# A change to a kernel

A Trainium2 kernel in raw Bass. Each change is traced through the code before it is run; then its result is given, and at the end why.

## The inputs

From the reference program:

~~~python
D_MODEL = 1024
BATCH = 1
SEQ = 1024
DEPTH = 1
GLA_HEADS = 4
GLA_DK = D_MODEL // 2 // GLA_HEADS
GLA_DV = D_MODEL // GLA_HEADS
GLA_RANK = 16
GLA_TAU = 16.0
GLA_CHUNK = 64
CONV_WIDTH = D_MODEL
CONV_K = 3
N_EXPERTS = 32
TOP_K = 4
D_FF = D_MODEL
SWIGLU_LIMIT = 7.0
SWIGLU_ALPHA = 1.702
EPS = 1e-6
QK_W = GLA_HEADS * GLA_DK
V_W = GLA_HEADS * GLA_DV
SPLITS = (QK_W, QK_W, V_W, V_W, GLA_RANK, CONV_WIDTH, CONV_WIDTH, CONV_WIDTH, D_MODEL, D_MODEL)
IN_PROJ_W = sum(SPLITS)
kernel_name = "hybrid_gla_shortconv_moe_block"
_drawn_inputs = setup_inputs
def setup_inputs(seed: int = 0) -> dict:
    key = jax.random.key(seed)
    ks = jax.random.split(key, 20)
    f32 = jnp.float32
    L, D, E, F = DEPTH, D_MODEL, N_EXPERTS, D_FF
    def nrm(k, shape, scale):
        return jax.random.normal(k, shape, f32) * scale
    return {
        "x": nrm(ks[0], (BATCH, SEQ, D), 1.0),
        "g_mix": 1.0 + nrm(ks[1], (L, D), 0.02),
        "w_in": nrm(ks[2], (L, D, IN_PROJ_W), D ** -0.5),
        "w_alpha_up": nrm(ks[3], (L, GLA_RANK, QK_W), GLA_RANK ** -0.5),
        "b_alpha": nrm(ks[4], (L, QK_W), 0.1),
        "g_gla": 1.0 + nrm(ks[5], (L, GLA_HEADS, GLA_DV), 0.02),
        "w_conv": nrm(ks[6], (L, CONV_K, CONV_WIDTH), CONV_K ** -0.5),
        "w_branch_a": nrm(ks[7], (L, V_W, D), V_W ** -0.5),
        "w_branch_b": nrm(ks[8], (L, CONV_WIDTH, D), CONV_WIDTH ** -0.5),
        "w_out": nrm(ks[9], (L, D, D), D ** -0.5),
        "g_ffn": 1.0 + nrm(ks[10], (L, D), 0.02),
        "w_router": nrm(ks[11], (L, D, E), D ** -0.5),
        "b_router": nrm(ks[12], (L, E), 0.01),
        "w_gate_up": nrm(ks[13], (L, E, D, 2 * F), D ** -0.5),
        "b_gate_up": nrm(ks[14], (L, E, 2 * F), 0.02),
        "w_down": nrm(ks[15], (L, E, F, D), F ** -0.5),
        "b_down": nrm(ks[16], (L, E, D), 0.02),
        "g_final": 1.0 + nrm(ks[17], (D,), 0.02),
    }
def setup_inputs(seed=0):
    import zlib
    import numpy as np
    out = dict(_drawn_inputs(seed))
    spreads = {}
    factors = {'b_gate_up': 5.851, 'b_down': 6.732, 'g_final': 2.873}
    for name, (base, spread) in spreads.items():
        noise = np.random.default_rng([zlib.crc32(name.encode()), seed]).standard_normal(out[name].shape)
        drawn = base * np.exp(spread * noise) if base else spread * noise
        out[name] = __import__('jax').numpy.asarray(drawn.astype(out[name].dtype))
    for name, factor in factors.items():
        out[name] = (out[name] * factor).astype(out[name].dtype)
    return out
~~~

## The kernel

This version passes the check below. Parts that the changes do not touch are left out, as marked.

~~~python
import math
from contextlib import ExitStack
import numpy as np
import concourse.bass as bass
from concourse import mybir
F32 = mybir.dt.float32
F32R = mybir.dt.float32r
BF16 = mybir.dt.bfloat16
I32 = mybir.dt.int32
U32 = mybir.dt.uint32
ALU = mybir.AluOpType
ACT = mybir.ActivationFunctionType
AX = mybir.AxisListType
P = 128
D = 1024
S = 1024
KT = D // P
TT = S // P
HEADS = 4
DK = D // 2 // HEADS
DV = D // HEADS
RANK = 16
# ... lines 23 to 25 left out
E = 32
TOP_K = 4
# ... lines 28 to 43 left out
NP = 256
PANELS = D // NP
BPP = NP // P
HALF = S // 2
RB = 4
NG = 4
SPILL = P // NG
# ... lines 51 to 54 left out
XROWS = S + P
NW = 512
MP = 12
GU = 8
WS = 4
RS = 12
OPEN = 8
ORDER = [(m, 0) for m in range(4, 10)] + [(m, 1) for m in range(4)] + [(10, 0), (11, 0)]
TAIL = (0, 1, 2, 3, 4, 5, 10, 11)
ROOM = 3 * S // 2
OWN = -(-S // SUPER)
FEWEST = -(-S * TOP_K // SUPER) - 1
HT = 3
# ... lines 68 to 74 left out
SEVENS = len(SEVEN_ORDER)
STREAMED = 8 * PANELS
# ... lines 77 to 82 stand in the diff
    return m - 2 if m > SEVEN * (SEVENS - 1) else m - 4
def low_rows(group):
    return slice(P // NG * group, P // NG * group + RANK)
def f32(ap):
    return ap.bitcast(F32)
def panel_view(w):
    return w.rearrange("(k p) n -> p k n", p=P)
def product(pe, out, left_hi, left_lo, right_hi, right_lo, first=True, last=True, kts=range(KT)):
    kts = list(kts)
    for k in kts:
        pe.matmul(out, left_hi(k), right_hi(k), start=first and k == kts[0], stop=False,
                  skip_group_check=True)
        pe.matmul(out, left_hi(k), right_lo(k), start=False, stop=False, skip_group_check=True)
        mm = pe.matmul(out, left_lo(k), right_hi(k), start=False, stop=last and k == kts[-1],
                       skip_group_check=True)
# ... lines 98 to 107 left out
class Ring:
    def __init__(self, nc, ctx, at):
        self.raw, self.lo, end = twins_at(nc, "ring_raw", [P, 2, KT, NP], at)
# ... lines 111 to 116 left out
    def load_half(self, sp, n, view, col, half):
        to = self.raw[:, n % 2].rearrange("p k n -> p (k n)").rearrange("p (k n) -> p k n", n=2 * NP)
# ... lines 119 to 138 left out
        both = self.hi[:, slot // 2].rearrange("p k n -> p (k n)")
# ... lines 140 to 158 left out
def norm_and_transpose(nc, x, g_mix, w_in, w_alpha_up, b_alpha, cst, h_hi, h_lo, alpha_lr, v, w_up, b_up, up_loaded,
                       ring, spare):
    w_view = panel_view(w_in)
    with ExitStack() as ctx:
        def sb(name, shape, dt=F32):
            return ctx.enter_context(nc.sbuf_tensor(f"n_{name}", shape, dt))
        def sem(name):
            return ctx.enter_context(nc.semaphore(f"n_{name}"))
# ... lines 167 to 171 left out
        low = sb("low", [P, TT, RANK])
# ... lines 173 to 175 left out
        turned = [ctx.enter_context(nc.psum_tensor(f"n_turned{s}", [P, D], F32)) for s in range(2)]
        p_low = [ctx.enter_context(nc.psum_tensor(f"n_low{h}", [P, HALF], F32)) for h in range(2)]
# ... lines 178 to 186 left out
        squared, rooted, inverted = sem("squared"), sem("rooted"), sem("inverted")
# ... lines 188 to 222 left out
            def step(ins):
                nonlocal n
                n += 1
                ins.then_inc(made, 1)
                pool.wait_ge(made, n)
# ... lines 228 to 241 left out
            step(pool.tensor_copy(cst["iota"][:, :], iota_i[:, :]))
# ... lines 243 to 247 left out
                step(pool.tensor_scalar(cst["base"][held_by, :], cst["part"][held_by, :],
                                        float(-E * quarter), None, ALU.add))
# ... lines 250 to 252 left out
            def root(i):
                act.wait_ge(x_loaded[i], 16)
                if i:
                    act.wait_ge(squared, i)
                act.activation(junk, xt[:, i], ACT.Square,
                               accum_out=stat[:, 0, i:i + 1]).then_inc(squared, 1)
                act.wait_ge(squared, i + 1)
                act.activation(stat[:, 1, i:i + 1], stat[:, 0, i:i + 1], ACT.Sqrt, bias=cst["eps"][:, :],
                               scale=1.0 / D).then_inc(rooted, 1)
# ... lines 262 to 311 left out
            def norm(i):
                dve.wait_ge(rooted, i + 1)
                dve.reciprocal(stat[:, 2, i:i + 1], stat[:, 1, i:i + 1]).then_inc(inverted, 1)
                dve.wait_ge(inverted, i + 1)
                if i == 0:
                    for a, signal in ((0, half_normed), (1, normed)):
                        c = slice(a * HALF, (a + 1) * HALF)
                        dve.wait_ge(g_done, a + 1)
                        dve.scalar_tensor_tensor(out=ht[:, 0, c], in0=xt[:, 0, c], scalar=stat[:, 2, 0:1], in1=g[:, c],
                                                 op0=ALU.mult, op1=ALU.mult).then_inc(signal, 1)
                    return
                if i >= 2:
                    dve.wait_ge(transposed, i - 1)
                dve.scalar_tensor_tensor(out=ht[:, i % 2], in0=xt[:, i], scalar=stat[:, 2, i:i + 1],
                                         in1=g[:, :], op0=ALU.mult, op1=ALU.mult).then_inc(normed, 1)
# ... lines 327 to 422 left out
        def sem(name):
            return ctx.enter_context(nc.semaphore(f"q_{name}"))
# ... lines 425 to 562 left out
        def sb(name, shape, dt=F32):
            return ctx.enter_context(nc.sbuf_tensor(f"c_{name}", shape, dt))
        def sem(name):
            return ctx.enter_context(nc.semaphore(f"c_{name}"))
# ... lines 567 to 610 left out
        scored, turned, masked, k_moved = sem("scored"), sem("turned"), sem("masked"), sem("k_moved")
        updated, stated = sem("updated"), sem("stated")
        out_done, squared, out_read = sem("out_done"), sem("squared"), sem("out_read")
        rooted, inverted = sem("rooted"), sem("inverted")
# ... lines 615 to 870 left out
            def step(ins):
                nonlocal steps
                steps += 1
                ins.then_inc(t_step, 1)
                dve.wait_ge(t_step, steps)
# ... lines 876 to 1142 left out
def join_branches(nc, w_branch_a, w_branch_b, w_out, cst, h_hi, m_lo, mix, v, m_hi, qk, qk_r, decay, decay_r, work, work_r,
                  ring, banks, gates, r_rows, signals, cleared):
    with ExitStack() as ctx:
        def sem(n):
            return ctx.enter_context(nc.semaphore(f"j_{n}"))
# ... lines 1148 to 1150 left out
        turned = [ctx.enter_context(nc.psum_tensor(f"j_turned{s}", [P, D], F32)) for s in range(2)]
# ... lines 1152 to 1265 left out
        def _(pe):
# ... lines 1267 to 1275 left out
            def channel(n, j, x_hi, x_lo, kts=range(KT)):
# ... lines 1277 to 1280 left out
                mm = channel_product(pe, ring, n, banks[r % RB][:, :], x_hi, x_lo, 2 * b + h, kts=kts,
# ... lines 1282 to 1294 left out
            for n in range(A, O):
# ... lines 1296 to 1298 left out
                for j in range(4):
                    if n == A and j < 2:
                        early, late = (3, 6) if j == 0 else (2, 4)
                        channel(n, j, a_hi, a_lo, kts=range(0, early))
                        turn(4 + 2 * j)
                        channel(n, j, a_hi, a_lo, kts=range(early, late))
                        turn(5 + 2 * j)
                        channel(n, j, a_hi, a_lo, kts=range(late, KT))
                    else:
                        if n == A and j == 2:
                            pe.wait_ge(a_lo_done, TT)
# ... lines 1310 to 1316 stand in the diff
        def sem(n):
            return ctx.enter_context(nc.semaphore(f"g_{n}"))
        def psum(n, shape):
            return ctx.enter_context(nc.psum_tensor(f"g_{n}", shape, F32))
        junk = sb("junk", [P, D])
        zero = sb("zero", [P, D])
        ht = sb("ht", [P, HT, D])
# ... lines 1324 to 1330 stand in the diff
        index, index_f = sb("index", [P, TT, 8], U32), sb("index_f", [P, TT, TOP_K])
        below, expo, gates, seat = (sb(n, [P, TT, TOP_K]) for n in ("below", "expo", "gates", "seat"))
# ... lines 1333 to 1340 stand in the diff
        expert, room, minus = sb("expert", [EX, 1]), sb("room", [EX, 1]), sb("minus", [EX, 1])
        add_row, add_spills, held = sb("add_row", [EX, 1]), sb("add_spills", [EX, 1]), sb("held", [EX, 1])
# ... lines 1343 to 1345 left out
        sel, key, quarter_f = sb("sel", [P, TT, 2, P], BF16), sb("key", [P, TT]), sb("quarter_f", [P, 1])
        row_i, row_b = sb("row_i", [P, TT, 2, 2], I32), sb("row_b", [P, TT, 2, 2], BF16)
        b_raw = ht[:, :, :].rearrange("p s d -> p (s d)")
        turned = [psum(f"turned{s}", [P, D]) for s in range(2)]
        banks = [psum(f"bank{b}", [P, 512]) for b in range(2)] + [turned[0][:, 0:512], turned[0][:, 512:D]]
        p_out, p_rank = banks[0:2]
        p_low, p_odd = psum("p_low", [P, 512]), psum("p_odd", [P, 512])
        p_logits, p_twice = p_low[:, NP:NP + E], (p_out, p_odd)
# ... lines 1354 to 1357 left out
        listed, blanked, cleared, scaled = sem("listed"), sem("blanked"), sem("cleared"), sem("scaled")
        squared, rooted, inverted, normed = sem("squared"), sem("rooted"), sem("inverted"), sem("normed")
        transposed, moved, low_done, low_moved, logged = (sem("transposed"), sem("moved"), sem("low_done"),
                                                          sem("low_moved"), sem("logged"))
# ... lines 1362 to 1365 left out
        slotted, sent = sem("slotted"), sem("sent")
        biased, keyed, selected = sem("biased"), sem("keyed"), sem("selected")
# ... lines 1368 to 1373 stand in the diff
        def _(sp):
            for c in range(PANELS):
# ... lines 1376 to 1379 left out
            sp.dma_start(wr[:, :, :], w_router.rearrange("(k p) e -> p k e", p=P)).then_inc(loaded, 16)
# ... lines 1381 to 1394 left out
            sp.dma_start(h_rows[S:XROWS, :], zero[:, :]).then_inc(finished, 16)
# ... lines 1396 to 1399 left out
            for m in range(2):
                load_panel(sp, w_gate_up, w_down, raw, signals.raw_loaded, m, 0)
# ... lines 1402 to 1418 stand in the diff
            def step(ins):
                nonlocal n
                n += 1
                ins.then_inc(listed, 1)
                pool.wait_ge(listed, n)
            pool.memset(b_raw[E:2 * E, :], 0.0).then_inc(b_cleared, 1)
            pool.wait_ge(b_cleared, 1)
            step(pool.memset(blank[:, :, :], 0))
            step(pool.iota(blank[:, :, 0], pattern=[[1, P]], base=S, channel_multiplier=0))
            for quarter in range(NG):
# ... lines 1429 to 1438 stand in the diff
            step(pool.memset(expert[upon, :], float(E - 1)))
            step(pool.memset(room[upon, :], 0.0))
            step(pool.memset(minus[:, :], -1.0))
            step(pool.memset(minus[upon, :], 0.0))
            step(pool.memset(count[upon, :], float(2 * E * ROOM)))
            step(pool.tensor_copy(live[:, :], cst["iota"][0:EX, 0:W]))
            step(pool.memset(live[upon, :], 0.0))
            step(pool.tensor_scalar(seat0[:, :], cst["iota"][0:EX, 0:W], float(SUPER), None, ALU.mult))
# ... lines 1447 to 1461 left out
            step(pool.tensor_scalar(b_raw[:, F:2 * F], b_raw[:, F:2 * F], 1.0, None, ALU.add))
            step(pool.tensor_copy(b_split[:, :], b_raw[:, :]))
            for quarter in PARTS[1:]:
                under = slice(E * quarter, P)
                step(pool.tensor_tensor(b_raw[under, :], b_raw[under, :], b_split[under, :], ALU.subtract))
# ... lines 1467 to 1485 stand in the diff
                act.wait_ge(taken, LAST + i + 1)
                if i:
                    act.wait_ge(squared, i)
                act.activation(junk[:, :], x2[:, i], ACT.Square, accum_out=stat[:, 0, i:i + 1]).then_inc(squared, 1)
            def root(i):
                act.wait_ge(squared, i + 1)
                act.activation(stat[:, 1, i:i + 1], stat[:, 0, i:i + 1], ACT.Sqrt, bias=cst["eps"][:, :],
                               scale=1.0 / D).then_inc(rooted, 1)
            def move(i):
                act.wait_ge(transposed, i + 1)
                if i >= 2:
                    act.wait_ge(low_done, i - 1)
                act.copy(xT[:, i % 2].rearrange("p k c -> p (k c)"), turned[i % 2][:, :]).then_inc(moved, 1)
            def move_low(i):
# ... lines 1500 to 1506 stand in the diff
            for j in range(HERE, KT):
                act.copy(m_hi[:, j], mix[:, j]).then_inc(m_hi_done, 1)
# ... lines 1509 to 1526 stand in the diff
                act.wait_ge(signals.raw_loaded[raw_slot(m)], OPEN + 32)
                act.copy(m_hi[:, 4 * m:4 * m + 2].rearrange("p k n -> p (k n)"),
                         raw[:, raw_slot(m)].rearrange("p k b n -> p (k b n)")).then_inc(signals.whi, 1)
            for r in range(2):
                act.wait_ge(signals.x_turned, OPEN + r + 1)
                act.copy(x_hi[:, 4 * r:4 * r + 4].rearrange("p k c -> p (k c)"),
                         turned[0][:, 512 * r:512 * r + 512]).then_inc(signals.xhi, 1)
        @block.vector
        def _(dve):
            done = 0
            def step(ins):
                nonlocal done
                done += 1
                ins.then_inc(chain, 1)
                dve.wait_ge(chain, done)
            def add(n, i):
# ... lines 1543 to 1548 left out
            def invert(i):
                dve.wait_ge(rooted, i + 1)
                dve.reciprocal(stat[:, 2, i:i + 1], stat[:, 1, i:i + 1]).then_inc(inverted, 1)
            def norm(i):
                if i == 0:
# ... lines 1554 to 1559 stand in the diff
                each = [P, TOP_K, E]
                dve.wait_ge(inverted, i + 1)
                dve.wait_ge(logged, i + 1)
                dve.scalar_tensor_tensor(out=logits[:, i], in0=p_logits[:, 0:E], scalar=stat[:, 2, i:i + 1], in1=br[:, :],
                                         op0=ALU.mult, op1=ALU.add).then_inc(logits_read, 1)
                dve.wait_ge(logits_read, i + 1)
                step(dve.max(top[:, i], logits[:, i]))
                dve.tensor_tensor(below[:, i], top[:, i, 0:TOP_K], top[:, i, 0:1].to_broadcast([P, TOP_K]),
                                  ALU.subtract).then_inc(shifted, 1)
                step(dve.max_index(index[:, i], top[:, i], logits[:, i]))
                step(dve.tensor_copy(index_f[:, i], index[:, i, 0:TOP_K]))
                step(dve.tensor_tensor(hot[:, i], cst["iota"][:, 0:E].unsqueeze(1).to_broadcast(each),
                                       index_f[:, i].unsqueeze(2).to_broadcast(each), ALU.is_equal))
                with nc.allow_low_precision(reason="sums of one 1 and zeros"):
                    dve.tensor_reduce(chosen[:, i], hot[:, i].rearrange("p k e -> p e k"), AX.X, ALU.add) \
                        .then_inc(picked, 1)
            def select(i):
                dve.wait_ge(ranked, i + 1)
# ... lines 1578 to 1587 stand in the diff
                    .then_inc(first_listed, 1)
                dve.tensor_scalar(slot_in[:, 1, 0:1], p_out[:, 2:3], p_out[:, 3:4], quarter_f[:, :], ALU.add, ALU.add) \
                    .then_inc(first_listed, 1)
            def seats(i):
                each = [P, TOP_K, E]
                dve.wait_ge(ranked, i + 1)
                dve.tensor_tensor(seated[:, i % 2], hot[:, i],
                                  p_rank[:, E * i:E * i + E].unsqueeze(1).to_broadcast(each), ALU.mult) \
# ... lines 1596 to 1616 stand in the diff
                dve.wait_ge(ready, TT + i + 1)
                out = x2[:, i, 0:2 * NP]
                dve.tensor_tensor(out, wide[i][:, :], out, ALU.add).then_inc(taken, 2)
# ... lines 1620 to 1622 left out
            for i in range(TT):
                add(O + 2, i)
                if i == 4:
                    ring.split_lo(dve, O + 3)
            dve.wait_ge(x_loaded[PANELS - 1], 16)
            dve.wait_ge(constant, 1)
            for i in range(TT):
                if i >= 2:
                    seats(i - 2)
                    select(i - 2)
                if i >= 1:
                    invert(i - 1)
                add(END - 1, i)
# ... lines 1636 to 1646 stand in the diff
            dve.wait_ge(signals.whi, OPEN + 1)
            dve.tensor_tensor(m_hi[:, 2:4].rearrange("p k n -> p (k n)"),
                              raw[:, raw_slot(0)].rearrange("p k b n -> p (k b n)"),
                              f32(m_hi[:, 0:2].rearrange("p k n -> p (k n)")), ALU.subtract).then_inc(signals.wlo, 1)
            dve.wait_ge(counted, 1)
            step(dve.tensor_copy(count[0:E, :], turned[1][0:E, 0:1]))
            step(dve.tensor_scalar(over[:, :, :], limits[:, :, :], count[:, :], None, ALU.is_lt))
            with nc.allow_low_precision(reason="sums of up to seven ones"):
                dve.tensor_reduce(owned[:, :], over[:, :, :], AX.X, ALU.add).then_inc(split_up, 1)
            dve.wait_ge(split_up, 1)
            dve.tensor_copy(terms[0:E, 4 * W:], owned[0:E, 0:1]).then_inc(chain, 1)
# ... lines 1658 to 1673 left out
            dve.scalar_tensor_tensor(out=terms[0:E, 0:W], in0=seat1[0:E, :], scalar=held[0:E, :], in1=owner[0:E, :],
                                     op0=ALU.is_lt, op1=ALU.mult).then_inc(split_up, 1)
            dve.scalar_tensor_tensor(out=terms[:, W:2 * W], in0=live[:, :], scalar=add_spills[:, :], in1=owner[:, :],
                                     op0=ALU.add, op1=ALU.mult).then_inc(split_up, 1)
# ... lines 1678 to 1683 stand in the diff
            dve.tensor_copy(now[:, 0:W - 1, 2:4], sums[:, 1:W, 0:4:3])
            dve.tensor_copy(where[:, :, 0:2], sums[:, :, 2:4])
            dve.tensor_scalar(where[:, :, 3], sums[:, :, 1], turned[1][:, 512:513], None, ALU.subtract)
# ... lines 1687 to 1698 stand in the diff
            def turn(i):
                pe.wait_ge(taken, LAST + i + 1)
                if i >= 2:
                    pe.wait_ge(moved, i - 1)
                for k in range(KT):
                    tr = pe.transpose(turned[i % 2][:, k * P:(k + 1) * P], x2[:, i, k * P:(k + 1) * P],
                                      cst["ident"][:, :])
                tr.then_inc(transposed, 1)
# ... lines 1707 to 1722 stand in the diff
                if i:
                    pe.wait_ge(seats_read, i)
# ... lines 1725 to 1727 left out
            def first_rows(i):
                pe.wait_ge(selected, i + 1)
                for a in range(2):
                    mm = pe.matmul(p_out[:, 2 * a:2 * a + 2], sel[:, i, a], row_b[:, i, a], start=i == 0 and a == 0,
                                   stop=i == TT - 1, skip_group_check=True)
                if i == TT - 1:
                    mm.then_inc(first_summed, 1)
# ... lines 1735 to 1760 left out
                    turn_back(i - 1)
            turn(TT - 1)
# ... lines 1763 to 1772 stand in the diff
                               stop=(j == TT - 1))
            mm.then_inc(counted, 1)
            pe.wait_ge(split_up, 1)
            pe.matmul(turned[1][0:EX, 2:4], cst["before"][0:EX, 0:EX], owned[:, :], start=True, stop=True) \
# ... lines 1777 to 1780 left out
            pe.wait_ge(signals.gathered[0], 16)
# ... lines 1782 to 1785 left out
class Signals:
    def __init__(self, nc, ctx):
        def sem(n):
            return ctx.enter_context(nc.semaphore(f"m_{n}"))
# ... lines 1790 to 1793 left out
        self.raw_loaded = [opened(f"raw_loaded{s}") for s in range(RS)]
# ... lines 1795 to 1803 left out
        self.turned = opened("turned")
# ... lines 1805 to 1807 left out
        self.xhi = opened("xhi")
        self.xlo = opened("xlo")
# ... lines 1810 to 1823 left out
        self.spill_in = opened("spill_in")
        self.in_listed = [sem(f"in_listed{x}") for x in range(2)]
# ... lines 1826 to 1837 stand in the diff
    with ExitStack() as ctx:
        def sb(n, shape, dt=F32):
            return ctx.enter_context(nc.sbuf_tensor(f"m_{n}", shape, dt))
        def psum(n):
            return ctx.enter_context(nc.psum_tensor(f"m_{n}", [P, 512], F32))
# ... lines 1843 to 1860 left out
        def end(n):
            return ctx.enter_context(nc.semaphore(f"m_{n}"))
        y_loaded, g_loaded, stored = [end(f"y_loaded{i}") for i in range(TT)], end("g_loaded"), end("stored")
        squared, rooted, inverted, normed = end("squared"), end("rooted"), end("inverted"), end("normed")
# ... lines 1865 to 1892 left out
        def _(sp):
            last = last_super(sp)
            held = registers(sp)
            def body(t, positions):
                hb, nb, _, e_next = about(sp, held, t)
                _, e = place_of(sp, held, t)
                for p in positions:
                    m, later = ORDER[p]
                    if m >= GU:
                        sp.wait_ge(signals.s_dn, 4 * nb + (OPEN + m - (MP - 1)))
                    elif later:
                        sp.wait_ge(signals.s_gu, GU * nb + (m + 1) * hb + OPEN)
                    else:
                        sp.wait_ge(signals.s_gu, GU * nb + (OPEN + m - (GU - 1)))
# ... lines 1907 to 1914 stand in the diff
            body(0, [p for p in range(MP) if ORDER[p][1]])
# ... lines 1916 to 1921 left out
            sp.wait_ge(signals.s_gu, GU * nb + 5 * hb + OPEN)
            sp.sem_inc(signals.waits_met, 1)
            sp.dma_start(g[:, :], g_final.partition_broadcast(P)).then_inc(g_loaded, 16)
# ... lines 1925 to 1940 left out
        def _(pool):
# ... lines 1942 to 1949 left out
            def gather(n, second, between):
                pool.wait_ge(signals.in_listed[0], 16 * n)
                pool.sem_inc(signals.waits_met, 1)
                pool.indirect_dma_start(out=xg[:, :], out_offset=None, in_=h_rows[:, :],
                                        in_offset=bass.IndirectOffsetOnAxis(ap=slot_in[:, 0, 0:1], axis=0)) \
# ... lines 1955 to 1968 left out
            def scatter(t, hb, nb):
                pool.wait_ge(signals.y_stored, 2 * t + (OPEN + 2))
                pool.sem_inc(signals.waits_met, 1)
                pool.indirect_dma_start(out=y_rows[:, :],
                                        out_offset=bass.IndirectOffsetOnAxis(ap=slot_out[:, 0, 0:1], axis=0),
                                        in_=y_out[:, :], in_offset=None, compute_op=ALU.add) \
                    .then_inc(signals.added[0], 16)
                with pool.If(hb > 0):
                    pool.wait_ge(signals.s_stored, OPEN + nb + 1)
                    pool.sem_inc(signals.waits_met, 1)
                    pool.indirect_dma_start(out=y_quarters,
                                            out_offset=bass.IndirectOffsetOnAxis(ap=slot_out[:, 1, 0:1], axis=0),
# ... lines 1981 to 1989 left out
            def body(t, first=False):
# ... lines 1991 to 2005 left out
                list_slots(slot_in, signals.in_listed, later_row, later)
                scatter(t, hb, nb)
            pool.indirect_dma_start(out=xs_g[:, :], out_offset=None, in_=h_quarters,
                                    in_offset=bass.IndirectOffsetOnAxis(ap=slot_in[:, 1, 0:1], axis=0)) \
# ... lines 2010 to 2016 stand in the diff
            pool.wait_ge(signals.x_turned, OPEN + 2)
# ... lines 2018 to 2033 left out
            pool.indirect_dma_start(out=xg[:, :], out_offset=None, in_=y_rows[:, :],
                                    in_offset=bass.IndirectOffsetOnAxis(ap=slot_out[:, 0, 0:1], axis=0)) \
                .then_inc(old_rows, 16)
            with pool.If(hb > 0):
                pool.wait_ge(signals.out_listed[1], 16 * NG * nb + 16 * NG)
                pool.sem_inc(signals.waits_met, 1)
                pool.indirect_dma_start(out=xs_g[:, :], out_offset=None, in_=y_quarters,
                                        in_offset=bass.IndirectOffsetOnAxis(ap=slot_out[:, 1, 0:1], axis=0)) \
# ... lines 2042 to 2106 left out
            def root(i, rows):
                if i:
                    act.wait_ge(squared, i)
                act.activation(junk[:, :], rows, ACT.Square, accum_out=stat[:, 0, i:i + 1]).then_inc(squared, 1)
                act.wait_ge(squared, i + 1)
                act.activation(stat[:, 1, i:i + 1], stat[:, 0, i:i + 1], ACT.Sqrt, bias=cst["eps"][:, :],
                               scale=1.0 / D).then_inc(rooted, 1)
# ... lines 2114 to 2187 left out
                dve.tensor_scalar(pick[:, a, :], cst["base"][:, :].to_broadcast([P, P]),
                                  expert_f[:, bass.ds(t, 1)], None, ALU.is_equal).then_inc(signal, 1)
# ... lines 2190 to 2258 left out
            def invert(i):
                dve.wait_ge(rooted, i + 1)
                dve.reciprocal(stat[:, 2, i:i + 1], stat[:, 1, i:i + 1]).then_inc(inverted, 1)
                dve.wait_ge(inverted, i + 1)
            def norm(i):
                invert(i)
                dve.scalar_tensor_tensor(out=y_tile(i), in0=y_tile(i), scalar=stat[:, 2, i:i + 1], in1=g[:, :],
                                         op0=ALU.mult, op1=ALU.mult).then_inc(normed, 1)
# ... lines 2267 to 2492 left out
def load_panel(sp, w_gate_up, w_down, raw, raw_loaded, m, e):
    gu_view = w_gate_up.rearrange("e (k p) (g j n) -> e p k g j n", p=P, g=2, j=2)
    dn_view = w_down.rearrange("e (k p) (b n) -> e p k b n", p=P, b=2)
    for half in range(2):
        if m < GU:
            src = gu_view[bass.ds(e, 1), :, 2 * (m % 4) + half, :, m // 4, :]
            src = src.rearrange("a p g n -> p (a g) n")
        else:
            src = dn_view[bass.ds(e, 1), :, 2 * (m - GU) + half, :, :]
            src = src.rearrange("a p b n -> p (a b) n")
        sp.dma_start(raw[:, raw_slot(m), half], src).then_inc(raw_loaded[raw_slot(m)], 16)
# ... lines 2504 to 2511 left out
def decoder_block(nc, x, g_mix, w_in, w_alpha_up, b_alpha, g_gla, w_conv, w_branch_a, w_branch_b, w_out,
                  g_ffn, w_router, b_router, w_gate_up, b_gate_up, w_down, b_down, g_final, out):
    gates = nc.dram_tensor("gates", (P, 2 * KT, S), F32, kind="Internal").ap()
    r_rows = nc.dram_tensor("r_rows", (P, TT, KT, P), F32, kind="Internal").ap()
    o_rows = nc.dram_tensor("o_rows", (P, TT, V_W), F32, kind="Internal").ap()
    h_rows = nc.dram_tensor("h_rows", (XROWS, D), F32, kind="Internal").ap()
    slot_rows = nc.dram_tensor("slot_rows", (E * ROOM, SLOT), I32, kind="Internal").ap()
    y_rows = nc.dram_tensor("y_rows", (XROWS, D), F32, kind="Internal").ap()
    with ExitStack() as whole:
        def sb(ctx, name, shape, dt=F32):
            return ctx.enter_context(nc.sbuf_tensor(name, shape, dt))
        cst = {"ident": sb(whole, "ident", [P, P]), "iota": sb(whole, "iota", [P, P]),
               "base": sb(whole, "base", [P, 1]),
               "eps": sb(whole, "eps", [P, 1]), "part": sb(whole, "part", [P, 1])}
        at = aligned(nc)
        raw = sb(whole, "raw", [P, RS, 2, 2, NW])
# ... lines 2528 to 2530 left out
        def late(name, shape, dt=F32):
            return whole.enter_context(nc.sbuf_tensor(name, shape, dt, side="right"))
        with ExitStack() as mixer:
            cst["before"] = sb(mixer, "before", [P, P], BF16)
            cst["ones16"] = sb(mixer, "ones16", [P, P], BF16)
            x2, h_hi = twins(nc, mixer, "h_hi", [P, KT, S])
            with ExitStack() as dense:
# ... lines 2538 to 2550 left out
                banks = [dense.enter_context(nc.psum_tensor(f"c_bank{b}", [P, 512], F32)) for b in range(RB)]
# ... lines 2552 to 2555 left out
            late("edge", [P, P // 2])
            x_hi, x_lo = late("x_hi", [P, KT, P], F32R), late("x_lo", [P, KT, P], F32R)
# ... lines 2558 to 2569 stand in the diff
    import concourse.bacc as bacc
    from concourse.bass_utils import run_bass_kernel_spmd
# ... lines 2572 to 2594 left out
~~~

## The check

Each version is built for the chip and then run in the instruction-level simulator with its race detector on. The run must end, and the outputs must be finite and agree with the reference within bounds. A version can fail by a data race, a semaphore race, a deadlock, NaN or inf, wrong values, a read of memory that it has not written, or a refusal by the build. The simulator fills memory that was never written with NaN and refuses most reads of bytes that still belong to an earlier tile.

## Change 1, to the kernel above

~~~diff
--- before.py
+++ after.py
@@ -77,6 +77,7 @@
 STREAM = BPP * (CONV_K - 1 + 2 * S)
 WORK = STREAM + 3 * S
 SLOT = 2 + 2 * NG
+LATE_T = 3
 PARTS = (0, 2, 3)
 GATE_MAX = LIMIT / (1.0 + math.exp(-ALPHA * LIMIT))
 def last_use(m):
@@ -1310,7 +1311,7 @@
                         channel(n, j, a_hi, a_lo)
 def output_and_route(nc, x, w_out, g_ffn, w_router, b_router, b_gate_up, b_down, w_gate_up, w_down, h_rows, y_rows,
                      slot_rows, cst, x2, mix, m_hi, m_lo, ring, now, where, expert_f, b_split, raw, slot_in, xg, xs_g,
-                     x_hi, x_lo, signals):
+                     x_hi, x_lo, end_slots, end_place, signals):
     with ExitStack() as ctx:
         def sb(n, shape, dt=F32):
             return ctx.enter_context(nc.sbuf_tensor(f"g_{n}", shape, dt))
@@ -1324,7 +1325,7 @@
         xT = sb("xT", [P, 2, KT, P])
         g, g_col = sb("g", [P, D]), sb("g_col", [P, KT])
         wr = sb("wr", [P, KT, E])
-        low = sb("low", [E, P])
+        low, fold = sb("low", [P, P]), sb("fold", [P, E])
         br = sb("br", [P, E])
         stat = sb("stat", [P, 3, TT])
         logits, top = sb("logits", [P, TT, E]), sb("top", [P, TT, 8])
@@ -1333,8 +1334,9 @@
         total, inv = sb("total", [P, TT]), sb("inv", [P, TT])
         hot, seated = sb("hot", [P, TT, TOP_K, E]), sb("seated", [P, 2, TOP_K, E])
         chosen = sb("chosen", [P, TT, E], BF16)
-        place = sb("place", [P, TT, TOP_K], I32)
-        slots = sb("slots", [P, TT, TOP_K, SLOT], I32)
+        place = sb("place", [P, TT - LATE_T, TOP_K], I32)
+        slots = sb("slots", [P, TT - LATE_T, TOP_K, SLOT], I32)
+        seat_no = sb("seat_no", [P, 2, P])
         blank = sb("blank", [P, P, SLOT], I32)
         limits, over, owned = sb("limits", [EX, 2, OWN]), sb("over", [EX, 2, OWN]), sb("owned", [EX, 2], BF16)
         count, first, upto = sb("count", [EX, 1]), sb("first", [EX, 2]), sb("upto", [EX, 1])
@@ -1368,6 +1370,10 @@
         first_summed, first_listed = sem("first_summed"), sem("first_listed")
         stored, finished = [sem(f"stored{s}") for s in range(HT)], sem("finished")
         block = ctx.enter_context(nc.Block())
+        def slots_of(i):
+            return slots[:, i] if i < TT - LATE_T else end_slots[:, i - (TT - LATE_T)]
+        def place_in(i):
+            return place[:, i] if i < TT - LATE_T else end_place[:, i - (TT - LATE_T)]
         O, END = 10 * PANELS, 11 * PANELS
         LAST, HERE, AHEAD, BEHIND = TT * (PANELS - 1), KT // 2, 2, 5
         @block.sync
@@ -1402,17 +1408,16 @@
             for i in range(TT):
                 sp.wait_ge(taken, LAST + i + 1)
                 sp.dma_start(y_rows[i * P:(i + 1) * P, :], x2[:, i]).then_inc(finished, 16)
-                if i == TT - 1:
-                    for m in range(2, 4):
-                        load_panel(sp, w_gate_up, w_down, raw, signals.raw_loaded, m, 0)
                 if i < TT - 2:
                     sp.wait_ge(normed, i + 1)
                     sp.dma_start(h_rows[i * P:(i + 1) * P, :], ht[:, i % HT]).then_inc(stored[i % HT], 16)
             for i in range(TT - 2, TT):
                 sp.wait_ge(normed, i + 1)
                 sp.dma_start(h_rows[i * P:(i + 1) * P, :], ht[:, i % HT]).then_inc(stored[i % HT], 16)
+            for m in range(2, GU):
+                load_panel(sp, w_gate_up, w_down, raw, signals.raw_loaded, m, 0)
             sp.wait_ge(finished, 16 * (TT + 2))
-            sp.wait_ge(sent, 16 * TT * TOP_K)
+            sp.wait_ge(sent, 16 * (TT - LATE_T) * TOP_K)
         @block.gpsimd
         def _(pool):
             n = 0
@@ -1429,10 +1434,11 @@
                 step(pool.iota(blank[:, :, 2 + 2 * quarter], pattern=[[NG, P]], base=NG * S + quarter,
                                channel_multiplier=0))
             pool.sem_inc(blanked, 1)
-            step(pool.iota(slots[:, :, :, 0], pattern=[[P, TT], [0, TOP_K]], base=0, channel_multiplier=1))
-            for quarter in range(NG):
-                step(pool.iota(slots[:, :, :, 2 + 2 * quarter], pattern=[[NG * P, TT], [0, TOP_K]], base=quarter,
-                               channel_multiplier=NG))
+            for to, start, tiles in ((slots, 0, TT - LATE_T), (end_slots, TT - LATE_T, LATE_T)):
+                step(pool.iota(to[:, :, :, 0], pattern=[[P, tiles], [0, TOP_K]], base=P * start, channel_multiplier=1))
+                for quarter in range(NG):
+                    step(pool.iota(to[:, :, :, 2 + 2 * quarter], pattern=[[NG * P, tiles], [0, TOP_K]],
+                                   base=NG * P * start + quarter, channel_multiplier=NG))
             upon = slice(E, EX)
             step(pool.tensor_copy(expert[:, :], cst["part"][0:EX, :]))
             step(pool.tensor_scalar(room[:, :], expert[:, :], float(ROOM), None, ALU.mult))
@@ -1467,19 +1473,18 @@
                 step(pool.tensor_copy(b_split[under, :], b_raw[under, :]))
             pool.sem_inc(biased, 1)
             pool.wait_ge(cleared, 16 * E * ROOM // (P * P))
-            for i in range(TT):
+            for i in range(TT - LATE_T):
                 pool.wait_ge(slotted, i + 1)
                 for k in range(TOP_K):
-                    if i == TT - 1 and k == 1:
-                        pool.wait_ge(first_listed, 2)
-                        for s in range(HT):
-                            pool.wait_ge(stored[s], 16 * len(range(s, TT, HT)))
-                        pool.indirect_dma_start(out=xg[:, :], out_offset=None, in_=h_rows[:, :],
-                                                in_offset=bass.IndirectOffsetOnAxis(ap=slot_in[:, 0, 0:1], axis=0)) \
-                            .then_inc(signals.gathered[0], 16)
                     pool.indirect_dma_start(out=slot_rows[:, :],
                                             out_offset=bass.IndirectOffsetOnAxis(ap=place[:, i, k:k + 1], axis=0),
                                             in_=slots[:, i, k, :], in_offset=None).then_inc(sent, 16)
+            pool.wait_ge(first_listed, 2)
+            for s in range(HT):
+                pool.wait_ge(stored[s], 16 * len(range(s, TT, HT)))
+            pool.indirect_dma_start(out=xg[:, :], out_offset=None, in_=h_rows[:, :],
+                                    in_offset=bass.IndirectOffsetOnAxis(ap=slot_in[:, 0, 0:1], axis=0)) \
+                .then_inc(signals.gathered[0], 16)
         @block.scalar
         def _(act):
             def square(i):
@@ -1500,7 +1505,7 @@
                 act.wait_ge(low_done, i + 1)
                 if i:
                     act.wait_ge(logged, i)
-                act.copy(low[:, :], p_low[0:E, 0:P]).then_inc(low_moved, 1)
+                act.copy(low[:, :], p_low[:, 0:P]).then_inc(low_moved, 1)
             def exps(i):
                 act.wait_ge(shifted, i + 1)
                 act.activation(expo[:, i, :], below[:, i, :], ACT.Exp, accum_out=total[:, i:i + 1]).then_inc(expd, 1)
@@ -1509,18 +1514,18 @@
             ring.split_hi(act, O + 1)
             for n in range(O + 2, END):
                 ring.split_hi(act, n)
-            for i in range(TT - 1):
+            for i in range(TT):
                 square(i)
                 move(i)
-                if i >= 1:
+                if i % 2:
+                    root(i)
+                    move_low(i)
+                    if i >= 2:
+                        exps(i - 2)
                     exps(i - 1)
-                root(i)
-                move_low(i)
-            square(TT - 1)
-            root(TT - 1)
-            move(TT - 1)
-            exps(TT - 2)
-            move_low(TT - 1)
+                else:
+                    move_low(i)
+                    root(i)
             exps(TT - 1)
             act.wait_ge(ready, 4 * TT)
             for m in range(2):
@@ -1554,6 +1559,7 @@
                     dve.wait_ge(biased, 1)
                 if i >= HT:
                     dve.wait_ge(stored[i % HT], 16 * (i // HT))
+                dve.wait_ge(inverted, i + 1)
                 dve.scalar_tensor_tensor(out=ht[:, i % HT], in0=x2[:, i], scalar=stat[:, 2, i:i + 1],
                                          in1=g[:, :], op0=ALU.mult, op1=ALU.mult).then_inc(normed, 1)
             def choose(i):
@@ -1578,10 +1584,8 @@
                 dve.scalar_tensor_tensor(out=key[:, i:i + 1], in0=p_rank[:, E * i:E * i + 1], scalar=1.0,
                                          in1=chosen[:, i, 0:1], op0=ALU.add, op1=ALU.mult).then_inc(keyed, 1)
                 dve.wait_ge(keyed, i + 1)
-                dve.tensor_scalar(sel[:, i, 0], cst["iota"][:, :], 1.0, key[:, i:i + 1], ALU.add, ALU.is_equal)
-                dve.tensor_scalar(sel[:, i, 1].rearrange("p (g c) -> p g c", g=NG),
-                                  cst["iota"][:, 0:SPILL].unsqueeze(1).to_broadcast([P, NG, SPILL]), 1.0 + P,
-                                  key[:, i:i + 1], ALU.add, ALU.is_equal).then_inc(selected, 1)
+                dve.tensor_scalar(sel[:, i].rearrange("p a c -> p (a c)"), seat_no[:, :, :].rearrange("p a c -> p (a c)"),
+                                  key[:, i:i + 1], None, ALU.is_equal).then_inc(selected, 1)
             def list_first():
                 dve.wait_ge(first_summed, 1)
                 dve.tensor_scalar(slot_in[:, 0, 0:1], p_out[:, 0:1], p_out[:, 1:2], None, ALU.add) \
@@ -1596,21 +1600,27 @@
                     .then_inc(seats_read, 1)
                 dve.wait_ge(seats_read, i + 1)
                 step(dve.tensor_reduce(seat[:, i], seated[:, i % 2], AX.X, ALU.add))
+                dve.scalar_tensor_tensor(out=place_in(i), in0=index_f[:, i], scalar=float(ROOM), in1=seat[:, i],
+                                         op0=ALU.mult, op1=ALU.add)
+            def weigh(i):
                 dve.wait_ge(expd, i + 1)
                 step(dve.reciprocal(inv[:, i:i + 1], total[:, i:i + 1]))
                 five = [P, TOP_K, SLOT // 2]
-                dve.tensor_scalar(f32(slots[:, i, :, 1:SLOT:2]), expo[:, i].unsqueeze(2).to_broadcast(five),
-                                  inv[:, i:i + 1], None, ALU.mult)
-                dve.scalar_tensor_tensor(out=place[:, i], in0=index_f[:, i], scalar=float(ROOM), in1=seat[:, i],
-                                         op0=ALU.mult, op1=ALU.add).then_inc(slotted, 1)
+                dve.tensor_scalar(f32(slots_of(i)[:, :, 1:SLOT:2]), expo[:, i].unsqueeze(2).to_broadcast(five),
+                                  inv[:, i:i + 1], None, ALU.mult).then_inc(slotted, 1)
             for j in range(HERE, KT):
                 dve.wait_ge(m_hi_done, j - HERE + 1)
                 dve.tensor_tensor(m_lo[:, j], mix[:, j], f32(m_hi[:, j]), ALU.subtract).then_inc(m_lo_done, 1)
             dve.memset(zero[:, :], 0.0).then_inc(zeroed, 1)
+            dve.tensor_scalar(seat_no[:, 0], cst["iota"][:, :], 1.0, None, ALU.add)
+            dve.tensor_scalar(seat_no[:, 1].rearrange("p (g c) -> p g c", g=NG),
+                              cst["iota"][:, 0:SPILL].unsqueeze(1).to_broadcast([P, NG, SPILL]), 1.0 + P, None, ALU.add)
             ring.split_lo(dve, O + 1)
             dve.wait_ge(loaded, 64)
             dve.tensor_tensor(wr[:, :, :], wr[:, :, :], g_col[:, :].unsqueeze(2).to_broadcast([P, KT, E]),
                               ALU.mult).then_inc(scaled, 1)
+            dve.tensor_reduce(fold[:, :], cst["ident"][:, :].rearrange("p (g e) -> p e g", g=NG), AX.X, ALU.add) \
+                .then_inc(scaled, 1)
             for c in range(2):
                 dve.wait_ge(x_loaded[c], 16)
             for i in range(TT):
@@ -1636,11 +1646,13 @@
                 if i >= 1:
                     choose(i - 1)
                     norm(i - 1)
+                if i >= 3:
+                    weigh(i - 3)
             seats(TT - 2)
+            invert(TT - 1)
+            norm(TT - 1)
+            choose(TT - 1)
             select(TT - 2)
-            invert(TT - 1)
-            choose(TT - 1)
-            norm(TT - 1)
             select(TT - 1)
             seats(TT - 1)
             list_first()
@@ -1678,6 +1690,14 @@
             dve.scalar_tensor_tensor(out=terms[:, 2 * W:3 * W], in0=seat0[:, :], scalar=add_row[:, :],
                                      in1=owner[:, :], op0=ALU.add, op1=ALU.mult).then_inc(split_up, 1)
             dve.tensor_scalar(terms[:, 3 * W:4 * W], owner[:, :], expert[:, :], None, ALU.mult).then_inc(split_up, 1)
+            for i in range(TT - LATE_T, TT):
+                weigh(i)
+            for r in range(2):
+                dve.wait_ge(signals.xhi, OPEN + r + 1)
+                dve.tensor_tensor(x_lo[:, 4 * r:4 * r + 4].rearrange("p k c -> p (k c)"),
+                                  turned[0][:, 512 * r:512 * r + 512],
+                                  f32(x_hi[:, 4 * r:4 * r + 4].rearrange("p k c -> p (k c)")),
+                                  ALU.subtract).then_inc(signals.xlo, 1)
             dve.wait_ge(summed, 1)
             sums = turned[1][:, 512:512 + 4 * W].rearrange("p (q s) -> p s q", q=4)
             dve.tensor_copy(now[:, :, 0:2], sums[:, :, 0:2])
@@ -1687,12 +1707,6 @@
             dve.tensor_copy(where[:, 0, 2:3], turned[1][:, 512 + 4 * W:512 + 4 * W + 1])
             dve.tensor_copy(expert_f[:, :], turned[1][:, 512 + 3 * W:512 + 4 * W]).then_inc(planned, 1)
             dve.wait_ge(planned, 1)
-            for r in range(2):
-                dve.wait_ge(signals.xhi, OPEN + r + 1)
-                dve.tensor_tensor(x_lo[:, 4 * r:4 * r + 4].rearrange("p k c -> p (k c)"),
-                                  turned[0][:, 512 * r:512 * r + 512],
-                                  f32(x_hi[:, 4 * r:4 * r + 4].rearrange("p k c -> p (k c)")),
-                                  ALU.subtract).then_inc(signals.xlo, 1)
         @block.tensor
         def _(pe):
             o_hi, o_lo = (lambda k: m_hi[:, k]), (lambda k: m_lo[:, k])
@@ -1707,16 +1721,19 @@
             def logit(i):
                 pe.wait_ge(moved, i + 1)
                 if i == 0:
-                    pe.wait_ge(scaled, 1)
+                    pe.wait_ge(scaled, 2)
                 else:
                     pe.wait_ge(low_moved, i)
                     pe.wait_ge(logits_read, i)
                 for k in range(KT):
-                    mm = pe.matmul(p_low[0:E, 0:P], wr[:, k], xT[:, i % 2, k], start=(k == 0), stop=(k == KT - 1))
+                    g = k % NG
+                    mm = pe.matmul(p_low[E * g:E * (g + 1), 0:P], wr[:, k], xT[:, i % 2, k], start=k < NG,
+                                   stop=k >= KT - NG, skip_group_check=True)
                 mm.then_inc(low_done, 1)
             def turn_back(i):
                 pe.wait_ge(low_moved, i + 1)
-                pe.transpose(p_logits[:, 0:E], low[:, :], cst["ident"][0:E, 0:E]).then_inc(logged, 1)
+                pe.matmul(p_logits[:, 0:E], low[:, :], fold[:, :], start=True, stop=True,
+                          skip_group_check=True).then_inc(logged, 1)
             def rank(i):
                 out = p_rank[:, E * i:E * i + E]
                 pe.wait_ge(picked, i + 1)
@@ -1763,10 +1780,11 @@
             rank(TT - 2)
             logit(TT - 1)
             turn_back(TT - 1)
-            for i in range(TT - 1):
+            for i in range(TT - 2):
                 first_rows(i)
             rank(TT - 1)
-            first_rows(TT - 1)
+            for i in range(TT - 2, TT):
+                first_rows(i)
             pe.wait_ge(moved, TT)
             for j in range(TT):
                 mm = pe.matmul(turned[1][0:E, 0:1], chosen[:, j], cst["ones16"][:, 0:1], start=(j == 0),
@@ -1826,12 +1844,13 @@
         self.out_listed = [sem(f"out_listed{x}") for x in range(2)]
         self.gathered = [sem(f"gathered{x}") for x in range(2)]
         self.first_spill = sem("first_spill")
+        self.end_sent = sem("end_sent")
         self.o_loaded = sem("o_loaded")
         self.gate_stored = [sem(f"gate_stored{s}") for s in range(2)]
         self.stream_stored = [sem(f"stream_stored{s}") for s in range(3)]
         self.added = [sem(f"added{x}") for x in range(2)]
 def experts(nc, w_gate_up, w_down, h_rows, y_rows, slot_rows, cst, now, where, expert_f, b_split, raw, w_first, x_hi,
-            x_lo, slot_in, xg, xs_g, signals, g_final, out):
+            x_lo, slot_in, xg, xs_g, end_slots, end_place, signals, g_final, out):
     h_quarters = h_rows.rearrange("r (g c) -> (r g) c", g=NG)
     y_quarters = y_rows.rearrange("r (g c) -> (r g) c", g=NG)
     out_quarters = out.rearrange("r (g c) -> (r g) c", g=NG)
@@ -1907,8 +1926,6 @@
                     sp.sem_inc(signals.waits_met, 1)
                     sp.wait_ge(signals.wlo, count(t, p - MP))
                     load_panel(sp, w_gate_up, w_down, raw, signals.raw_loaded, m, e_next if later else e)
-            for m in range(4, GU):
-                load_panel(sp, w_gate_up, w_down, raw, signals.raw_loaded, m, 0)
             sp.wait_ge(signals.panel_done, OPEN + 2)
             for m in range(GU, MP):
                 load_panel(sp, w_gate_up, w_down, raw, signals.raw_loaded, m, 0)
@@ -2010,7 +2027,13 @@
                 .then_inc(signals.first_spill, 16)
             pool.wait_ge(signals.gathered[0], 16)
             pool.sem_inc(signals.rows_in, 1)
+            for i in range(LATE_T):
+                for k in range(TOP_K):
+                    pool.indirect_dma_start(out=slot_rows[:, :],
+                                            out_offset=bass.IndirectOffsetOnAxis(ap=end_place[:, i, k:k + 1], axis=0),
+                                            in_=end_slots[:, i, k, :], in_offset=None).then_inc(signals.end_sent, 16)
             pool.wait_ge(signals.first_spill, 16)
+            pool.wait_ge(signals.end_sent, 16 * LATE_T * TOP_K)
             first_second, _, second, _ = about(pool, here, 0)
             row, _ = place_of(pool, ahead, 1)
             list_slots(slot_in, signals.in_listed, row, second)
@@ -2558,12 +2581,14 @@
             now, where = late("now", [P, W, 4], I32), late("where", [P, W, 4], I32)
             expert_f, b_split = late("expert_f", [P, W]), late("b_split", [P, 3 * F], BF16)
             slot_in, xg, xs_g = late("slot_in", [P, 2, 2], I32), late("xg", [P, D]), late("xs_g", [P, D // NG])
+            end_slots = late("end_slots", [P, LATE_T, TOP_K, SLOT], I32)
+            end_place = late("end_place", [P, LATE_T, TOP_K], I32)
             clear_signals(nc, cleared)
             output_and_route(nc, x, w_out, g_ffn, w_router, b_router, b_gate_up, b_down, w_gate_up, w_down, h_rows, y_rows,
                              slot_rows, cst, x2, mix, m_hi, h_lo, ring, now, where, expert_f, b_split, raw, slot_in, xg,
-                             xs_g, x_hi, x_lo, signals)
+                             xs_g, x_hi, x_lo, end_slots, end_place, signals)
         experts(nc, w_gate_up, w_down, h_rows, y_rows, slot_rows, cst, now, where, expert_f, b_split, raw, m_hi, x_hi,
-                x_lo, slot_in, xg, xs_g, signals, g_final, out)
+                x_lo, slot_in, xg, xs_g, end_slots, end_place, signals, g_final, out)
 _INS = ["x", "g_mix", "w_in", "w_alpha_up", "b_alpha", "g_gla", "w_conv", "w_branch_a", "w_branch_b", "w_out",
         "g_ffn", "w_router", "b_router", "w_gate_up", "b_gate_up", "w_down", "b_down", "g_final"]
 def kernel(**inputs):
~~~

### Trace

1. Hunks, in order.
 - `LATE_T = 3`. New operands `end_slots`, `end_place`.
 - `low` becomes [P, P]. New `fold` [P, E] and `seat_no` [P, 2, P]. `slots` and `place` shrink to 5 tiles.
 - SP: panels 2 to 7 load after the last `h_rows` stores; `sent` wait becomes 16·5·4 = 320.
 - Pool: iotas for both slot buffers; scatters for 5 tiles, then the `xg` gather.
 - ACT: full-height `low` copy; `root`, `move_low`, `exps` reordered.
 - DVE: `norm` waits `inverted`; `select` fills `sel` with one instruction; `weigh` split from `seats`; tail reordered; `x_lo` moved ahead of `summed`.
 - PE: `logit` in four column groups, `turn_back` a matmul with `fold`, `first_rows(6)` after `rank(7)`.
 - Experts: the last 12 scatters, `end_sent`, panels 4 to 7 removed there; allocations.

2. `logit`: k = 0..7, g = k % 4, outputs at partitions 0, 32, 64, 96 of one bank, `start=k < NG`. Could one start wipe another group's sum? The Trainium skill's PSUM page says a first matmul clears bits over its bank and only the quadrants it writes. Each group owns one quadrant, so k = 4..7 accumulate onto k = 0..3. Matmuls complete in program order, so the increment on k = 7 covers all eight.

3. `fold[p, e]` sums `ident[p, 32g+e]` over g, giving 1 where p % 32 = e. So `low.T @ fold` is [tokens, E], the sum of four partials: the same logits. `fold` is written before the second `scaled` increment, and `logit(0)` waits `scaled, 2`. `low` is rewritten only after `logged, i`. `p_logits` shares the `p_low` bank, but the next `logit` waits `logits_read, i`, and `turn_back` waits `low_moved, i + 1`. Those lines keep DVE and ACT off the bank.

4. ACT order. i=0: square, move, move_low, root. i=1: square, move, root, move_low, exps(0). i=3: the same, with exps(1), exps(2). i=7: exps(5), exps(6), then exps(7) after the loop. Does `move_low(2)` before `root(2)` deadlock? It needs `logit(2)`, hence `logits_read` 2 from `choose(1)`, hence `root(1)`, already issued. `exps(2)` at i=3 needs `choose(2)` in DVE trip 3, which comes before that trip's `weigh(0)`. `weigh(1)` in trip 4 needs `expd` 2, supplied at ACT i=3; `weigh(4)` in trip 7 needs `expd` 5, supplied at i=5. No cycle in the printed parts; some PE loop lines are left out.

5. Scatter data. `place_in(i)` carries no increment of its own, but `weigh(i)` runs later on DVE's strict-FIFO queue, after a completed reciprocal, and signals `slotted`. Pool waits `slotted` 1..5; `weigh(0..4)` are in trips 3..7. Tiles 5..7 are weighed before `planned` is awaited, and scattered in the experts block, as `now` and `where` are likewise consumed there. `end_sent` reaches 16·12 = 192, the waited value, before the `list_slots` call.

6. `seat_no` holds 1..128, then 129..160 four times: the same comparands as the removed pair of instructions. It is written long before the first `select`, with several `chain` waits between. Shapes are [P, 256] on both sides.

7. `x_lo` ahead of `summed`: PE reaches `gathered[0]` independently of `x_lo`, and the gather needs `first_listed` 2 and the stores, all earlier on DVE or SP. DVE finishes its `terms` inputs and `split_up` increments before blocking on `xhi`, so nothing waits in a circle. Panels 2 to 7 go to `raw`; whether any left-out alias shares the slots of panels 4 to 7 is not visible, and nothing rests on it.

8. DVE tail against `p_rank`. `p_out, p_rank = banks[0:2]`, so every tile's 32 columns of `p_rank` lie in one 2 KiB bank. Who keeps `rank(i + 1)` from writing while DVE reads tile i? `rank` waits `picked, i+1` and `seats_read, i`. Two functions read the bank as `p_rank`: `seats(i)`, whose read signals `seats_read`, and `select(i)`, which reads `p_rank[:, E * i:E * i + 1]` and signals `keyed`.

9. In the loop, trip 3 runs `seats(1)`, `select(1)`, then `choose(2)`. `rank(2)` waits `picked` 3, from `choose(2)`, behind `select(1)` on DVE, so that read is finished. The old tail was also `seats(6)`, `select(6)`, `choose(7)`; in addition PE ran `first_rows(6)`, waiting `selected` 7, only after all of this was available.

10. The new tail is `seats(6)`, `invert(7)`, `norm(7)`, `choose(7)`, `select(6)`, `select(7)`. PE runs `first_rows(0..5)`, whose highest wait is `selected` 6, met by `select(5)` in trip 7. Then `rank(7)` waits `picked` 8, from the last instruction of `choose(7)`, and `seats_read` 7, from `seats(6)`. Both are issued before `select(6)`. `first_rows(6)`, the remaining place waiting for `selected` 7, now follows `rank(7)`.

11. Does anything else hold `rank(7)`? `select(6)` waits only `ranked` 7, already met, so it starts as `choose(7)` ends, just when `picked` 8 releases PE. PE writes columns 224..255 over 128 partitions while DVE reads column 192 over 128 partitions of the same bank. The Trainium skill states that a TensorE write and a VectorE read of one bank and quadrant collide even at disjoint columns. The `seats_read` wait in the passing code has the same purpose, since tile columns never overlap. The tail of `rank` is left out; its printed waits give no order against `keyed` or `selected`.

12. Remaining places: `select(7)` and `seats(7)` wait `ranked` 8 and no later `rank` exists. `norm(7)` waits `stored[1]` at 32, from tiles 1 and 4, which SP stores in its main loop. ROOM, seat and slot arithmetic is unchanged.

13. The one fault found is the unordered pair `select(6)` read and `rank(7)` write on the `p_rank` bank, with near-simultaneous release. Values and progress otherwise hold. The forecast is a data race reported as a PSUM bank conflict.

Verdict before the run: it fails with a data race (chance of passing: 12 in 100).

### Result

The version failed with a data race.

~~~text
PsumBankConflict: PSUM bank conflict (core 0): PE WRITE(g_bank1) and the earlier DVE READ(g_bank1) both use PSUM bank 5, partitions 0-31, and nothing orders them: the earlier instruction is DVE instruction #827 and engine PE is only synchronized with DVE instructions through #826.
Prior Instruction I-8728 : DVE TensorScalarPtr wait:S[g_ranked]>=7 out=[dt.float32@g_key_set+6:[[8, 128], [1, 1]]] in=[dt.float32@g_bank1_set+192:[[512, 128], [1, 1]], 1, dt.bfloat16@g_chosen_set+192:[[256, 128], [1, 1]]] op0=AluOpType.add reverse0=False op1=AluOpType.mult reverse1=False apply_transpose=False is_tensor_scalar_addr=False is_scalar_tensor_tensor=True is_tensor_tensor_scan=False negate_second_output=False  update:S[g_keyed]++1
Current Instruction I-9628 :  PE Matmult wait:S[g_seats_read]>=7 out=[dt.float32@g_bank1_set+224:[[512, 128], [1, 32]]] in=[dt.bfloat16@g_chosen_set:[[256, 128], [1, 32]], dt.bfloat16@ones16_set:[[128, 128], [1, 128]]] start_tensor_calc=True stop_tensor_calc=False tile_size=(128, 128) tile_position=(0, 0) 
~~~

## Trying a fix

Steps 8 to 11 already found this: DVE #827 is `select(6)` reading `g_bank1` column 192, PE I-9628 is `rank(7)` writing columns 224 to 255, and `seats_read` 7 stops at #826. A repair can order the write after `keyed` 7. The wait belongs in `rank`, which keeps the new tail order.

~~~diff
--- before.py
+++ after.py
@@ -1740,4 +1740,5 @@
                 if i:
                     pe.wait_ge(seats_read, i)
+                    pe.wait_ge(keyed, i)
                 for j in range(i):
                     pe.matmul(out, cst["ones16"][:, :], chosen[:, j], start=(j == 0), stop=False)
~~~

The instruction that increments `keyed` is the bank read itself, so `rank(7)` now follows it. In the loop `select(i - 1)` precedes `choose(i)`, and in the tail `select(6)` needs only `ranked` 7, so no circle forms. Each further `keyed` increment needs the `rank` after its wait. The remaining risk is a second fault behind the first, likely in left-out aliases of panels 4 to 7 or in the end scatters. Chance of passing: 85 in 100.

The patched version passed the check.

The run confirms that the added wait closes the race; the patched version was not run on a chip. It cures the fault and gives up only the overlap of `rank(7)` with the key read of `select(6)`. For tiles 1 to 6 the wait adds no order, as `select(i - 1)` already precedes `choose(i)`. The try's "`seats_read` 7 stops at #826" is wrong: #826 is the reduce that ends `choose(7)` and raises `picked` 8. `seats(6)` raised `seats_read` 7 earlier.

## Why change 1 failed

The Trainium skill's PSUM page gives the deciding rule: a TensorE write and a VectorE read in one bank and quadrant collide even at disjoint columns. In the passing kernel `select(TT - 2)` stood before `choose(TT - 1)`, and `first_rows(6)`, waiting `selected` 7, stood before `rank(TT - 1)`. Change 1 removed both protections.

On a chip an overlap raises `PSUM_COLLISION` and the read mostly returns wrong data, so a chip is exposed too (not run).

The trace in hindsight. The forecast was right. Step 11 decided it, on steps 8 and 10.

Step 9 is false in "only after all of this was available": the old `first_rows(6)` waited `selected` 7, which `select(6)` gives before `choose(7)`, so `choose(7)` was not needed. That wait still ordered the read before `rank(7)`.

Step 7 rested partly on left-out PE lines for its no-circle claim, and said so only for the aliases of `raw`. Step 4 noted its left-out loop lines. The patched version keeps the logit groups, `fold`, ACT order, late scatters and moved `x_lo`, and it passed, so no fault shows there in the simulator.

To carry over. When reads of a PSUM bank are moved later on VectorE, or a TensorE consumer is moved past the next write to that bank, list each read of the bank in the quadrants written and check that it is ordered against the write, even where columns are disjoint. The write, or a TensorE instruction before it, can wait on a count raised by that read or by a later VectorE compute instruction, or the read can wait for the write.
